# A change to a kernel

A Trainium2 kernel in raw Bass. Each change is traced through the code before it is run; then its result is given, and at the end why.

## The inputs

From the reference program:

~~~python
D_MODEL = 1024
BATCH = 1
SEQ = 256
DEPTH = 2
HEAD_DIM = 64
NSA_HEADS = 8
NSA_KV_GROUPS = 2
NSA_HPG = NSA_HEADS // NSA_KV_GROUPS
MOBA_HEADS = 8
CMP_STRIDE = 16
CMP_LEN = 2 * CMP_STRIDE
CMP_HIDDEN = 128
SEL_BLOCK = 64
SEL_TOPK = 16
WINDOW = 512
MOBA_BLOCK = 256
MOBA_TOPK = 3
Q_CHUNK = 128
ROPE_THETA = 10000.0
D_FF = -(-8 * D_MODEL // (3 * 256)) * 256
NEG = -1e30
FORCE_SCORE = 1e4
NSA_QW = NSA_HEADS * HEAD_DIM
NSA_KVW = NSA_KV_GROUPS * HEAD_DIM
NSA_GATEW = NSA_HEADS * 3
MOBA_W = MOBA_HEADS * HEAD_DIM
BRANCH_GATEW = 2 * D_MODEL
IN_SPLITS = (NSA_QW, NSA_KVW, NSA_KVW, NSA_KVW, NSA_KVW, NSA_KVW, NSA_KVW, NSA_GATEW, MOBA_W, MOBA_W, MOBA_W, BRANCH_GATEW)
IN_COLS = NSA_QW + 6 * NSA_KVW + NSA_GATEW + 3 * MOBA_W + BRANCH_GATEW
CHUNK = 64
Q_BLOCK = 128
MEM_LEN = 256
NORM_EPS = 1e-6
D_FF_2 = 2816
DIFF_HEADS = 4
DIFF_HEAD_DIM = 64
DIFF_V_DIM = 2 * DIFF_HEAD_DIM
SB_HEADS = 8
SB_HEAD_DIM = 64
A_QK_WIDTH = 2 * DIFF_HEADS * DIFF_HEAD_DIM
def setup_inputs(seed=0):
    out = dict(first_inputs(seed))
    for name, value in second_inputs(seed + 1).items():
        if name != "x":
            out[name + "_2"] = value
    return out
def setup_inputs(seed=0):
    import zlib
    import numpy as np
    out = dict(_drawn_inputs(seed))
    spreads = {}
    factors = {'norm_mix': 8.0,
     'norm_ffn': 5.013,
     'nsa_q_gain': 8.0,
     'nsa_k_gain': 8.0,
     'nsa_cmp_pe': 3.975,
     'moba_q_gain': 8.0,
     'moba_k_gain': 8.0,
     'ffn_norm_2': 3.946,
     'mix_norm_2': 3.044,
     'diff_q_norm_2': 7.067,
     'diff_k_norm_2': 7.668,
     'diff_subln_2': 7.844,
     'mla_q_norm_2': 8.0,
     'mla_kv_norm_2': 8.0,
     'mla_qk_norm_q_2': 8.0,
     'mla_qk_norm_k_2': 8.0,
     'xm_norm_2': 8.0,
     'xm_mem_norm_2': 8.0,
     'xm_q_norm_2': 8.0,
     'xm_k_norm_2': 8.0}
    for name, (base, spread) in spreads.items():
        noise = np.random.default_rng([zlib.crc32(name.encode()), seed]).standard_normal(out[name].shape)
        drawn = base * np.exp(spread * noise) if base else spread * noise
        out[name] = __import__('jax').numpy.asarray(drawn.astype(out[name].dtype))
    for name, factor in factors.items():
        out[name] = (out[name] * factor).astype(out[name].dtype)
    return out
~~~

## The kernel

This version passes the check below. Parts that the changes do not touch are left out, as marked.

~~~python
from contextlib import ExitStack
import numpy as np
import concourse.bass as bass
from concourse import mybir
ALU = mybir.AluOpType
ACT = mybir.ActivationFunctionType
AX = mybir.AxisListType
F32 = mybir.dt.float32
F32R = mybir.dt.float32r
I32 = mybir.dt.int32
BF16 = mybir.dt.bfloat16
P = 128
D, S, L = 1024, 256, 2
DC = D // P
TT = S // P
# ... lines 16 to 40 left out
HEADS, LAG, UNITS = 24, 2, 2
ATT, FILL, SIDE, ROTATING = (0, 1), (2, 3), (6, 7), (0, 1, 2, 3, 4, 5)
# ... lines 43 to 62 left out
    out, at = {}, 0
# ... lines 64 to 74 left out
    def sig(self, name, *keys, by=1):
        n = self.count[name] = self.count.get(name, 0) + by
        for key in keys:
            assert key not in self.marks, key
            self.marks[key] = (name, n)
        self.last[name.split("_")[0]] = (name, n)
        return self.sems(name), by
    def at(self, key):
        if self.known is None:
            return self.sems("dve_step"), 1
        name, n = self.known[0][key]
        return self.sems(name), n
# ... lines 87 to 89 left out
    def bank(self, key):
        return 0 if self.known is None else self.known[1][key]
# ... lines 92 to 180 left out
def build(nc, w, known):
# ... lines 182 to 188 left out
    with ExitStack() as ctx:
# ... lines 190 to 196 left out
        tally = Tally(sems, known)
        sig, at, own = tally.sig, tally.at, tally.own
# ... lines 199 to 206 left out
        sq = sb("sq", [P, 2, 512])
# ... lines 208 to 224 left out
        ss = sb("ss", [P, 4, 8])
        rs = sb("rs", [P, 4, 8])
# ... lines 227 to 235 left out
        rcol = sb("rcol", [P, 4, TT])
# ... lines 237 to 242 left out
        _, hid_hl = overlay(("gap1", [P, 6144], F32), ("hid_hl", [P, 2, FC, S], F32R))
        _, lat_hl, _, mem_hl = overlay(("gap2", [P, 6144], F32), ("lat_hl", [P, 2, 6, S], F32R),
                                       ("gap3", [P, 5120], F32),
                                       ("mem_hl", [P, 2, DC, S], F32R))
        (y_mix,) = overlay(("y_mix", [P, 2, YL], F32R))
        _, y_ab = overlay(("gap4", [P, 6144], F32), ("y_ab", [P, 2, DC, S], F32R))
        _, y_x0, _, y_x1 = overlay(("gap5", [P, 8192], F32), ("y_x0", [P, 2, 4, S], F32R),
                                   ("gap6", [P, 2048], F32), ("y_x1", [P, 2, 4, S], F32R))
        y_x = (y_x0, y_x1)
        _, ukv_even = overlay(("gap7", [P, 16384], F32), ("ukv_even", [P, 2, UKV], F32R))
# ... lines 253 to 257 left out
        psum = ctx.enter_context(nc.psum_tensor("psum", [P, 8, 512], F32))
# ... lines 259 to 267 left out
        ident, ones, tri = con("ident"), con("ones"), con("tri")
# ... lines 269 to 294 left out
            def until(self, key, ahead=0, **how):
                last = n = panel_no[key]
                while ahead and n + 1 < len(panels):
                    n += 1
                    if panels[n][1] == "split":
                        last = n
                        ahead -= 1
                while self.next <= last:
                    name, kind, _ = panels[self.next]
                    if kind == "split":
                        self.one(name, **how)
                    elif kind == "ada" and self.ada is not None:
                        self.ada(name)
                    self.next += 1
# ... lines 309 to 329 left out
        squares = tok[:, 4096:6144].rearrange("p (c s) -> p c s", s=S)
# ... lines 331 to 354 left out
        def by_token(a):
            return a[:, 0:2 * 4].rearrange("p (t n) -> p t n", t=TT)
        mem = feat[:, 4096:6144].rearrange("p (c s) -> p c s", s=S)
        q_sq = squares[:, 0:4, :]
        q_factor = sums[:, 16:32, :].rearrange("p a t -> p (a t)").rearrange(
            "p (t n) -> p t n", t=TT)
        kv_x = [a.rearrange("p (t n) -> p t n", t=TT) for a in (feat[:, 6144:8192], tok[:, 0:2048])]
        x_t = [a.rearrange("p (a j s) -> p a j s", a=2, s=S)
# ... lines 363 to 461 left out
        before = dict(SEQ)
        after = {prev: st for st, prev in SEQ}
        after[prev] = None
# ... lines 465 to 538 left out
        def _(act):
# ... lines 540 to 555 left out
            def stats(st, src, dst, chunks, width, ready, prior, meanwhile):
# ... lines 557 to 563 left out
                act.wait_ge(*at(("full", ("stats", st))))
# ... lines 565 to 587 left out
            n_sq = [0]
            def evacuate(job, out, parts=(), scale=None, to=sq):
# ... lines 590 to 598 left out
                for i, (c0, n, width, key) in enumerate(parts):
                    k = n_sq[0]
                    n_sq[0] += 1
                    if k >= 2:
                        act.wait_ge(*at(("sq read", k - 2)))
# ... lines 604 to 608 left out
            def column_rstd(key, i, width, scaled=False):
                if scaled:
                    act.wait_ge(*at(("variance", key)))
                    src = vcol[:]
                else:
                    act.wait_ge(*at(("full", ("stats", key))))
# ... lines 615 to 658 left out
            def rsqrts(squared):
                for k, n, width in squared:
                    act.wait_ge(*at(("sq read", k)))
                    rsqrt(rs[:, k % 4, 0:n], ss[:, k % 4, 0:n], width, "act_rs", ("rs", k))
            def copies(job, dst, scale=None):
                act.wait_ge(*at(("full", job)))
                shape = dst.shape
                src = psum[0:shape[0], tally.bank(job), :]
                n = 1
                for d in shape[1:]:
                    n *= d
                src = src[:, 0:n]
                if len(shape) == 3:
                    src = src.rearrange("p (a b) -> p a b", b=shape[2])
                kw = {} if scale is None else {"scale": scale}
                run(dst, src, ACT.Copy, "act_copied", ("copied", job), ("free", job), **kw)
            def y_copies(job, c, to):
                act.wait_ge(*at(("full", job)))
                run(to[:, 0, c:c + 2, :], psum[:, tally.bank(job), :].rearrange(
                    "p (a b) -> p a b", b=S), ACT.Copy, "act_hi", ("y hi", job))
# ... lines 679 to 735 left out
            def first_block(l):
# ... lines 737 to 774 left out
                base = n_att[0]
                n_att[0] += HEADS
                more = beside(l)
                for i in range(HEADS + LAG + 1):
# ... lines 779 to 784 left out
                    if i == 0:
# ... lines 786 to 789 left out
                        act.wait_ge(*at(("sq read", k - 2)))
# ... lines 791 to 795 left out
                        act.wait_ge(*at(("sq read", k)))
# ... lines 797 to 836 left out
            def ffn(f):
                st = ("ffn", f)
                if plain(st):
                    splits.until((("up", f), 0, 1), 1)
                    act.wait_ge(*at(("full", ("stats", st))))
# ... lines 842 to 875 left out
            def diff_mixer():
# ... lines 877 to 915 left out
                base = n_att[0]
                n_att[0] += len(heads)
                more = beside()
# ... lines 919 to 938 left out
                more = kv_beside(0)
                for i in range(11):
# ... lines 941 to 956 left out
                    if i == 2:
                        for t in range(TT):
                            act.wait_ge(*at(("subln squares", t)))
# ... lines 960 to 977 left out
            def mla_mixer():
# ... lines 979 to 1007 left out
                def q_out(i):
# ... lines 1009 to 1011 left out
                    act.wait_ge(*at(("sq read", k - (2 if i else 1))))
# ... lines 1013 to 1022 left out
                def kv_up_out(i):
                    k = n_sq[0]
                    n_sq[0] += 1
                    act.wait_ge(*at(("column done", "latk")))
                    if i:
                        act.wait_ge(*at(("sq read", k - 2)))
                    both_t = []
                    for t in range(TT):
                        job, scale = (("ukv", i), t), rcol[:, 3, t:t + 1]
                        b = psum[:, tally.bank(job), :].rearrange("p (h n) -> p h n", n=P)
                        act.wait_ge(*at(("full", job)))
                        run(k_sq[:, 256 * t:256 * t + 256].rearrange("p (h n) -> p h n", n=HD),
                            b[:, :, 0:HD], ACT.Square, "act_sq", *([("sq", k)] if t else []),
# ... lines 1036 to 1038 left out
                        both_t.append((t, job, b, scale))
                    for t, job, b, scale in both_t:
                        run(mla_v[:, t, 4 * i:4 * i + 4, :], b[:, :, HD:P], ACT.Copy,
                            "act_step", ("mla v", i, t), ("free", job), scale=scale)
                    rsqrts([(k, 2 * 4, MQ)])
                def turned_in(g):
                    for j in range(2):
                        copies(("tr mla", 1, 2 * g + j), mla_t[0:MQ, g % 2, 1, 2 * j:2 * j + 2, :])
# ... lines 1047 to 1055 left out
                base = n_att[0]
                n_att[0] += len(heads)
                for i in range(len(heads) + LAG + 1):
                    if LAG <= i < len(heads) + LAG:
                        turned_copy(heads[i - LAG], base + i - LAG)
                    if i < len(heads):
                        exps(heads[i], base + i, heads[i]["n"])
# ... lines 1063 to 1078 left out
                    if i == 10:
                        turned_in(3)
                        splits.until((("wout", 3), 0, 1))
                    if i == 15:
                        for j in range(2):
                            y_copies(("tr y", "mla", j), 2 * j, y_ab)
                mixer_out(1, "mla", y_ab)
            def cross(l):
# ... lines 1087 to 1093 stand in the diff
                    act.wait_ge(*at(("full", job)))
                    run(x_t[l][:, 0, 2 * j:2 * j + 2, :], b, ACT.Copy, "act_copied",
# ... lines 1096 to 1109 stand in the diff
                for i in range(len(heads) + LAG + 1):
                    if LAG <= i < len(heads) + LAG:
# ... lines 1112 to 1124 stand in the diff
                first_block(l)
                ffn(l)
            for l in range(L):
                ffn(2 + 2 * l)
                (diff_mixer, mla_mixer)[l]()
                cross(l)
                ffn(3 + 2 * l)
        @block.tensor
        def _(pe):
            holder, opened = {}, {}
            whole = {st for st, _ in SEQ}
            def open_bank(key, pool=ROTATING):
                bank = min(pool, key=lambda b: opened.get(b, -1))
                if bank in holder:
                    pe.wait_ge(*at(("free", holder[bank])))
                holder[bank], opened[bank] = key, len(tally.banks)
                tally.banks[key] = bank
                return psum[:, bank, :]
            def open_pair(key):
                first = min((0, 2, 4), key=lambda b: max(opened.get(b, -1), opened.get(b + 1, -1)))
                for bank in (first, first + 1):
                    if bank in holder:
                        pe.wait_ge(*at(("free", holder[bank])))
# ... lines 1148 to 1150 left out
            def early_stats(st):
                def product_of_sum():
                    b = open_bank(("stats", st))
                    pe.wait_ge(*at(("squares sum", st)))
                    pe.matmul(b[:, 0:S], ones, squares[:, 0, :], start=True, stop=False,
                              skip_group_check=True)
                return product_of_sum
            def warm(n, out=None):
                out = psum[:, 7, 256:512] if out is None else out
# ... lines 1160 to 1162 left out
            def stats(st, sq_t, chunks, first=0, b=None):
                b = open_bank(("stats", st)) if b is None else b
                for c in range(first, chunks):
                    pe.wait_ge(*at(("squares", st, c)))
                    mm = pe.matmul(b[:, 0:S], ones, sq_t[:, c, :], start=c == 0,
                                   stop=c == DC - 1 or c == chunks - 1, skip_group_check=True)
                mm.then_inc(*sig("pe_stats", *([] if chunks < DC and first == 0 and st in whole
                                               else [("full", ("stats", st))])))
# ... lines 1171 to 1193 left out
            def whole_of(steps):
                for _ in steps:
                    pass
            def advance(steps, n):
                for _ in range(n):
                    next(steps, None)
            def row_stats(st):
                b = open_bank(("stats", st), SIDE)
                pe.wait_ge(*at(("squares sum", st)))
                pe.matmul(b[:, 0:S], ones, squares[:, 0, :], start=True, stop=False,
                          skip_group_check=True)
                stats(st, squares, DC, 4, b)
            def column_stats(key, chunks):
                b = open_bank(("stats", key), SIDE)
                for t in range(TT):
                    for n, (a, ready) in enumerate(chunks):
                        if t == 0:
                            pe.wait_ge(*at(ready))
                        mm = pe.matmul(b[:, t:t + 1], a[:, P * t:P * t + P], ones[:, 0:1],
                                       start=n == 0, stop=n == len(chunks) - 1)
                mm.then_inc(*sig("pe_stats", ("full", ("stats", key))))
            def x_squares(st):
                return [(squares[:, 0, :], ("squares sum", st))] + [
                    (squares[:, c, :], ("squares", st, c)) for c in range(4, DC)]
            def tokens_out(*args, **how):
                whole_of(tokens_steps(*args, **how))
            def features_out(*args, **how):
                whole_of(features_steps(*args, **how))
            def tokens_steps(name, g, depths, width, pieces, src, ready=None, pool=ROTATING):
                banks = [[open_bank(job(t), pool) for t in range(TT)] for _, _, job in pieces]
                k0 = 0
                for n, depth in enumerate(depths):
# ... lines 1226 to 1228 left out
                    for k in range(depth):
                        if ready is not None:
# ... lines 1231 to 1244 left out
            def features_steps(name, g, depths, width, jobs, src, ready=None, before_last=None,
                               pool=ROTATING, apart=False, wide=0, lazy=False):
                banks = {}
                def bank_of(j):
                    if j not in banks:
                        banks[j] = open_pair(jobs[j]) if j < wide else open_bank(jobs[j], pool)
                    return banks[j]
                if not wide and not lazy:
                    for j in range(len(jobs)):
                        bank_of(j)
                mid = None
                if before_last is not None:
                    mid = before_last()
                k0 = 0
                for n, depth in enumerate(depths):
                    key = (name, g, n)
                    hl = [part(key, i, depth, width) for i in range(2)]
                    pe.wait_ge(*at(("lo", key)))
                    order = [(k, m) for k in range(depth) for m in range(2 * len(jobs))]
# ... lines 1264 to 1270 stand in the diff
                            mid()
                        if ready is not None and k > seen:
                            pe.wait_ge(*at(ready(k0 + k)))
                            seen = k
                        c = P * m if name[0] != "up" else 256 * (m % 2) + P * (m // 2)
                        last = n == len(depths) - 1 and k == depth - 1
                        wt = [a[:, k, c:c + P] for a in hl]
# ... lines 1278 to 1284 left out
                        done = k == depth - 1 and m == 2 * len(jobs) - 1
                        keys = ([("full", jobs[m // 2])] * (last and m % 2 == 1) +
# ... lines 1287 to 1289 left out
                        if m == 2 * len(jobs) - 1:
                            yield
                    k0 += depth
            def plain_out(st, depths, src, ready=None, then=None, between=None):
                for g in range(2):
                    jobs = [(st, 2 * g + i) for i in range(2)]
                    if g == 1 and between is not None:
                        between()
                    features_out(st, g, depths, 512, jobs, src,
# ... lines 1299 to 1301 left out
                                 (lambda: early_stats(then)) if g == 1 and then is not None
                                 else None, apart=g == 1)
                if then is not None:
                    stats(then, squares, DC, 4, psum[:, tally.banks[("stats", then)], :])
                    warm(WARM_NORM if then[0] != "cross" else 0)
            def transposes(job, inputs, ready=(), pool=ROTATING):
                b = open_bank(job, pool)
# ... lines 1309 to 1320 left out
            def open_outs(st, banks):
                for bank in banks:
                    open_bank(("out", st, bank), (bank,))
            def head_steps(heads, scores_need=None, weighted_need=None):
                base = n_att[0]
                n_att[0] += len(heads)
                def scores(i):
# ... lines 1328 to 1331 left out
                    b = open_bank(job, ATT)
# ... lines 1333 to 1346 left out
                def weighted(i):
# ... lines 1348 to 1358 left out
                    mm.then_inc(*sig("pe_out", ("pv", base + i), *(
# ... lines 1360 to 1419 left out
            def first_block(l):
# ... lines 1421 to 1475 left out
                more = beside(l)
# ... lines 1477 to 1484 left out
                for i in range(HEADS + LAG + 1):
# ... lines 1486 to 1525 left out
                    if i == 8:
                        for j in range(2):
                            transposes(("tr mq", l, j),
# ... lines 1529 to 1531 left out
                                       [("head", l, "mq", t) for t in range(TT)], SIDE)
# ... lines 1533 to 1539 left out
                    if i == 21:
                        for j in range(2):
                            transposes(("tr y", l, 0, j),
                                       [y[:, 0, t, P * (2 * j + a):P * (2 * j + a) + P]
                                        for a in range(2) for t in range(TT)],
                                       [("y", ("win", l))], SIDE)
                    if i == 24:
                        moba_turn(l, 0)
                    if i in ADA_AT and pending:
                        ada_cols(*pending.pop(0), SIDE if i < 10 else (4, 5))
                whole_of(more)
                moba_turn(l, 1)
                for g in range(2):
                    features_out(("w_up_moba", l), g, (4,), 512,
# ... lines 1554 to 1556 left out
                plain_out(("wout", l), (4, 4), h, lambda k: ("merged", l, k), ("ffn", l))
            def ffn(f):
                st = ("ffn", f)
                pending = list(ADA_GROUPS.get(st, ()))
                for i in range(FC // 2):
                    steps = features_steps(("up", f), i, (4, 4), 512,
                                           [("ffn", f, 2 * i + j) for j in range(2)], h,
                                           (lambda k: ("h", st, k)) if i == 0 else None, wide=2 if i else 0)
                    if i == 0 and plain(st):
                        advance(steps, 4)
                        row_stats(st)
                    whole_of(steps)
                    if pending and i >= 2 and i % 2 == 0:
                        ada_cols(*pending.pop(0), SIDE)
                def two_more():
                    for group in pending[0:2]:
                        ada_cols(*group, SIDE)
# ... lines 1574 to 1576 left out
                for group in pending[2:]:
                    ada_cols(*group, SIDE)
# ... lines 1579 to 1584 left out
            def mixer_out(l, name, src, ready):
                jobs = [(("wout", 2 + l), q) for q in range(4)]
                steps = features_steps(("wout", 2 + l), 0, (4, 4), 512, jobs[0:2], src,
                                       lambda k: ("y lo", ("tr y", name, k // 2)))
                advance(steps, 4)
                y_transposes(name, (2, 3), ready, SIDE)
                whole_of(steps)
                features_out(("wout", 2 + l), 1, (4, 4), 512, jobs[2:4], src, apart=True)
            def kv_steps(l):
                for g in range(2):
# ... lines 1595 to 1601 stand in the diff
                    b = open_bank("qk gain", SIDE)
                    pe.wait_ge(*at("qk gain row"))
                    pe.matmul(b[0:MQ, 0:1], rot[0:1, 1, 0:MQ], ones[0:1, 0:1], start=True,
                              stop=True).then_inc(*sig("pe_stats", ("full", "qk gain")))
                def abin(i, ready=None, pool=ROTATING):
                    return tokens_steps("abin", i, (4, 4), 512,
                                        [(0, 512, lambda t: (("abin", i), t))], h, ready, pool=pool)
                steps = abin(0, lambda k: ("h", st, k))
                advance(steps, 4)
                column_stats(st, x_squares(st))
                gain_column()
                whole_of(steps)
                whole_of(abin(1))
# ... lines 1615 to 1623 left out
                advance(steps, 5)
                turn_in(0, SIDE)
                whole_of(steps)
                turn_in(1, SIDE)
                def beside():
                    for i in (3, 4, 5):
                        yield from abin(i, pool=FILL)
                more = beside()
# ... lines 1632 to 1635 left out
                for i in range(8 + LAG + 1):
                    if i < 8:
                        scores(i)
                    if LAG <= i < 8 + LAG:
                        turn(i - LAG)
                    if i > LAG:
                        weighted(i - LAG - 1)
                    advance(more, beside_diff(i))
                    if i == 0:
                        column_stats("mem", [(mem_sq[:, 0, :], ("squares sum", "mem"))])
                    if i == 8:
                        turn_in(2, ATT)
                    if i == 9:
                        turn_in(3, ATT)
                pe.wait_ge(*at(("copied", ("tr ab", 3, 1))))
                stick = ATT + SIDE
                more = kv_steps(0)
                zq, zk = ab_t[:, 2], ab_t[:, 3]
                for i in range(11):
                    if i < 8:
                        b = open_bank(("z", i), stick)
# ... lines 1657 to 1689 left out
            def mla_mixer():
# ... lines 1691 to 1731 left out
                for i in range(MH + LAG + 1):
                    if i < MH:
                        scores(i)
                    if LAG <= i < MH + LAG:
                        turn(i - LAG)
                    if i > LAG:
                        weighted(i - LAG - 1)
# ... lines 1739 to 1742 left out
                    if i == 3:
                        whole_of(up_q(2, beside))
                    if i == 4:
                        whole_of(up_kv(2, beside))
                    if i == 5:
                        turn_in(0, 2, beside)
                        last_q = up_q(3, beside)
                        advance(last_q, 2)
                    if i == 6:
                        turn_in(1, 2, beside)
                        whole_of(last_q)
                    if i == 7:
                        whole_of(up_kv(3, beside))
                    if i == 9:
                        turn_in(0, 3, FILL)
                    if i == 10:
                        turn_in(1, 3, FILL)
# ... lines 1760 to 1762 left out
            def latents_and_rotated(between):
                latents, rotated = open_bank(("dkv", 0)), open_bank("krope t")
# ... lines 1765 to 1780 left out
                                     c == 0, c == DC - 1)
                        keys = ([("full", "krope t")] * (c == DC - 1) + [("used", key)] * (k == 3))
                        if keys:
                            mm.then_inc(*sig("pe_features", *keys))
            def cross(l):
                st = ("cross", l)
                steps = features_steps(("xq", l), 0, (4, 4), 512, [(("xq", l), j) for j in range(2)],
# ... lines 1788 to 1836 stand in the diff
            for l in range(L):
                ffn(2 + 2 * l)
                (diff_mixer, mla_mixer)[l]()
                cross(l)
                ffn(3 + 2 * l)
        @block.vector
        def _(dve):
            def tt(out, a, b, op, name="dve_step", *keys):
                dve.tensor_tensor(out, a, b, op).then_inc(*sig(name, *keys))
            def ts(out, a, s1, s2, op0, op1, name="dve_step", *keys):
                if s2 is None:
# ... lines 1848 to 1850 left out
            def stt(out, a, s, b, op0, op1, name="dve_step", *keys, **kw):
                dve.scalar_tensor_tensor(out=out, in0=a, scalar=s, in1=b, op0=op0, op1=op1,
                                         **kw).then_inc(*sig(name, *keys))
            def settle():
                dve.wait_ge(*own("dve"))
            def over(a, n, width):
                return a.unsqueeze(2).broadcast_to([a.shape[0], n, width])
            def refine(r, half, t):
# ... lines 1859 to 1862 left out
                stt(r, t, 1.5, r, ALU.add, ALU.mult)
# ... lines 1864 to 1879 left out
            def ada_add(key):
# ... lines 1881 to 1883 left out
                if half == 0 and ada_before(l, i) is not None:
                    dve.wait_ge(*at(("full", ("ada", *ada_before(l, i)))))
                for k in range(4):
# ... lines 1887 to 1891 left out
                    else:
                        stt(acc, v[:, k, :], c, acc, ALU.mult, ALU.add, "dve_ada", *keys)
            splits = Splits(split, ada_add)
            def norm(st, chunks, gain, dst, src, shift, first, g=0, vectors=None):
                dve.wait_ge(*at(("ln", st)))
                job = ("stats", st)
# ... lines 1898 to 1909 left out
                for c in range(chunks + 1):
                    apart = vectors is not None and c == 4
# ... lines 1912 to 1928 left out
            n_sq = [0]
            def head_sums(n, width, rows_=P, plus=None, of=sq):
                k = n_sq[0]
                n_sq[0] += 1
                dve.wait_ge(*at(("sq", k)))
                if k >= 4:
                    dve.wait_ge(*at(("rs", k - 4)))
# ... lines 1936 to 1998 left out
            def refine_heads(k, n, width, rows_=P):
                dve.wait_ge(*at(("rs", k)))
                half, t = small[0:rows_, 0, 0:n], small[0:rows_, 1, 0:n]
                ts(half, ss[0:rows_, k % 4, 0:n], -0.5 / width, -0.5 * EPS, ALU.mult, ALU.add)
                refine(rs[0:rows_, k % 4, 0:n], half, t)
# ... lines 2004 to 2036 left out
            def y_lo(job, c, to):
                dve.wait_ge(*at(("y hi", job)))
                tt(to[:, 1, c:c + 2, :], psum[:, tally.bank(job), :].rearrange(
                    "p (a b) -> p a b", b=S), to[:, 0, c:c + 2, :].bitcast(F32), ALU.subtract,
                   "dve_lo", ("y lo", job), ("free", job))
            def x_update(st, gate, depth, take=()):
                nxt = after[st]
                def early_sum():
                    dve.wait_ge(*at(("squares", nxt, 3)))
# ... lines 2046 to 2137 left out
            def first_block(l):
# ... lines 2139 to 2186 left out
                for i in ORDER:
                    splits.until((("win", l), i, 1), 2)
                    ks = [head_sums(n, HD) for t in range(TT) for _, _, n, _ in per[i]]
# ... lines 2190 to 2263 left out
                base = len(att_log)
                more = beside()
# ... lines 2266 to 2369 left out
            def gated(f, i, times=None):
                if i < FC:
# ... lines 2372 to 2384 left out
                    elif times is None:
                        dve.tensor_copy(out, src).then_inc(*sig("dve_freed", *sums_))
# ... lines 2387 to 2436 left out
            def kv_beside(l):
                ks = []
# ... lines 2439 to 2448 left out
            def diff_mixer():
# ... lines 2450 to 2458 left out
                dve.tensor_copy(rot[0:1, 1, HD:MQ], ones[0:1, 0:MR]).then_inc(
# ... lines 2460 to 2466 left out
                for i in range(2):
                    splits.until(("abin", i, 1), 2)
                    ks = [head_sums(8, HD) for t in range(TT)]
# ... lines 2470 to 2477 left out
                def mem_sum():
                    dve.wait_ge(*at(("squares", "mem", DC - 1)))
# ... lines 2480 to 2497 left out
                more = beside()
# ... lines 2499 to 2543 left out
                def difference_normed():
                    for t, (one, two) in enumerate(maps):
                        dve.wait_ge(*at(("subln rs", t)))
# ... lines 2547 to 2554 left out
                more = kv_beside(0)
# ... lines 2556 to 2612 left out
            def mla_mixer():
# ... lines 2614 to 2616 left out
                def latents(name, job, chunks):
                    dve.wait_ge(*at(("squares", name, chunks[-1])))
# ... lines 2619 to 2647 left out
                def rotated():
                    dve.wait_ge(*at(("krope sq", 1)))
# ... lines 2650 to 2655 left out
                def next_sums():
                    k = n_sq[0]
                    n_sq[0] += 1
                    dve.wait_ge(*at(("sq", k)))
                    dve.wait_ge(*at(("rs", k - 4)))
# ... lines 2661 to 2674 left out
                def k_head(i):
                    k = next_sums()
                    each = ss[:, k % 4, 0:2 * 4]
                    dve.tensor_reduce(each, k_sq.rearrange("p (h d) -> p h d", d=HD), AX.X,
                                      ALU.add).then_inc(*sig("dve_ss"))
# ... lines 2680 to 2690 left out
                    tt(raw_k[:, :, :, HD:MQ],
                       krope[:, :, 0, :].unsqueeze(2).broadcast_to([P, TT, 4, MR]),
                       r.broadcast_to([P, TT, 4, MR]), ALU.mult, "dve_head", ("mla head", 1, i))
                def turned_in(g):
                    for j in range(2):
                        job = ("tr mla", 0, 2 * g + j)
                        dve.wait_ge(*at(("full", job)))
                        ts(mla_t[0:MQ, g % 2, 0, 2 * j:2 * j + 2, :].rearrange(
                            "p h s -> p (h s)"), psum[0:MQ, tally.bank(job), :], qk_gain[:],
                           None, ALU.mult, None, "dve_freed", ("copied", job), ("free", job))
# ... lines 2701 to 2706 left out
                def part_out(i, pv):
# ... lines 2708 to 2712 left out
                    for t in range(TT):
                        bank = 4 + 2 * i + t
                        tt(y[:, i, t, :].rearrange("p (h d) -> p h d", d=MV),
                           psum[:, bank, :].rearrange("p (h d) -> p h d", d=MV),
                           over(wt[:, t, 8 * i:8 * i + 8], 8, MV), ALU.mult, "dve_y",
                           ("free", ("out", ("mla", 0), bank)), *([("y", f"mla {i}")] if t else []))
                heads = loop_heads(("mla", 0))
                base = len(att_log)
                for i in range(len(heads) + LAG + 1):
# ... lines 2722 to 2743 left out
                    if i == 11:
                        part_out(0, base + 7)
                    if i == 12:
                        splits.until((("wout", 3), 0, 1))
                    if i == 15:
                        for j in range(2):
                            y_lo(("tr y", "mla", j), 2 * j, y_ab)
                part_out(1, base + 15)
                mixer_out(1, "mla", y_ab)
            def cross(l):
# ... lines 2754 to 2778 stand in the diff
                    dve.reciprocal(wt[:, :, 2 * j:2 * j + 2], sums[:, 2 * j:2 * j + 2, :].rearrange(
                        "p h t -> p t h")).then_inc(*sig("dve_step"))
                    settle()
                    for t in range(TT):
                        tt(y[:, 0, t, S * j:S * j + S].rearrange("p (h d) -> p h d", d=P),
                           psum[:, 4 + 2 * j + t, 0:S].rearrange("p (h d) -> p h d", d=P),
                           over(wt[:, t, 2 * j:2 * j + 2], 2, P), ALU.mult, "dve_y",
                           ("free", ("out", st, 4 + 2 * j + t)), *([("y", st, j)] if t else []))
                heads = loop_heads(st)
                base = len(att_log)
# ... lines 2789 to 2803 stand in the diff
                first_block(l)
                ffn(l)
            for l in range(L):
                plain_ffn(2 + 2 * l)
                (diff_mixer, mla_mixer)[l]()
                cross(l)
                plain_ffn(3 + 2 * l)
# ... lines 2811 to 2815 left out
def shape_constants():
# ... lines 2817 to 2825 left out
    parts = {
        "ident": np.eye(P), "ones": np.ones((P, P)), "tri": (q > k).astype(np.float64),
# ... lines 2828 to 2833 left out
    for name, width in (("", HD), ("r", MR)):
# ... lines 2835 to 2838 left out
        if width == HD:
            parts["inv"] = np.broadcast_to(inv, (P, 32))
# ... lines 2841 to 2862 left out
    for _ in range(2):
# ... lines 2864 to 2872 left out
~~~

## The check

Each version is built for the chip and then run in the instruction-level simulator with its race detector on. The run must end, and the outputs must be finite and agree with the reference within bounds. A version can fail by a data race, a semaphore race, a deadlock, NaN or inf, wrong values, a read of memory that it has not written, or a refusal by the build. The simulator fills memory that was never written with NaN and refuses most reads of bytes that still belong to an earlier tile.

## Change 1, to the kernel above

~~~diff
--- before.py
+++ after.py
@@ -1087,7 +1087,8 @@
                 st = ("cross", l)
                 splits.until((("xq", l), 0, 1), 1)
                 column_rstd(st, 0, D)
-                splits.until((("xq", l), 0, 1), 2)
+                for j in range(2):
+                    copies(("tr x", l, j), x_t[l][:, 1, 2 * j:2 * j + 2, :])
                 for j in range(2):
                     job = (("xq", l), j)
                     b = psum[:, tally.bank(job), :].rearrange("p (a s) -> p a s", s=S)
@@ -1096,14 +1097,12 @@
                         ("copied", job), scale=col("xm_q_norm_2", l))
                     run(q_sq[:, 2 * j:2 * j + 2, :], b, ACT.Square, "act_squares",
                         ("squares", ("q", l), j), ("free", job))
+                ks = []
                 for j in range(2):
-                    copies(("tr x", l, j), x_t[l][:, 1, 2 * j:2 * j + 2, :])
-                k = n_sq[0]
-                n_sq[0] += 1
-                rsqrts([(k, 8, P)])
+                    ks.append(n_sq[0])
+                    n_sq[0] += 1
+                rsqrts([(ks[0], 4, P)])
                 more = kv_beside(1) if l == 0 else iter(())
-                for _ in range(4):
-                    next(more, None)
                 heads = loop_heads(st)
                 base = n_att[0]
                 n_att[0] += len(heads)
@@ -1112,13 +1111,17 @@
                         turned_copy(heads[i - LAG], base + i - LAG)
                     if i < len(heads):
                         exps(heads[i], base + i, heads[i]["n"])
+                    if i == 0:
+                        rsqrts([(ks[1], 4, P)])
+                    if i == 4 and l:
+                        splits.until((("wout", 4 + l), 1, 0))
                     for _ in range(2):
                         next(more, None)
                     if i == 5:
                         y_copies(("tr y", st, 0), 0, y_x[l])
+                y_copies(("tr y", st, 1), 2, y_x[l])
                 for _ in more:
                     pass
-                y_copies(("tr y", st, 1), 2, y_x[l])
                 splits.until((("wout", 4 + l), 1, 0))
                 raw_inputs(("ffn", 3 + 2 * l))
             for l in range(L):
@@ -1264,7 +1267,9 @@
                     if (wide or lazy) and (ready is None or name[0] == "ffnout"):
                         order.sort(key=lambda km: km[1] // 2)
                     if (apart or mid is not None) and n == len(depths) - 1:
-                        order.sort(key=lambda km: km[1])
+                        shared = 0 if apart is True else int(apart)
+                        order.sort(key=lambda km: (km[0] >= shared, km[1] if km[0] >= shared
+                                                   else km[0]))
                     seen = -1
                     for k, m in order:
                         if mid is not None and n == len(depths) - 1 and (k, m) == (0, 2):
@@ -1595,7 +1600,7 @@
                     yield from tokens_steps(("xkv", l), g, (4, 4), 512,
                                             [(0, 512, lambda t, g=g: ((("xkv", l), g), t))], mem_hl,
                                             (lambda k: ("h", ("mem", l), k)) if g == 0 else None,
-                                            pool=(4, 5) if l == 1 and g == 0 else FILL)
+                                            pool=SIDE if l == 1 and g == 0 else FILL)
             def diff_mixer():
                 st = ("mix", 2)
                 def gain_column():
@@ -1788,49 +1793,59 @@
                                        h, lambda k: ("h", st, k), apart=True)
                 advance(steps, 4)
                 column_stats(st, x_squares(st))
-                whole_of(steps)
                 for j in range(2):
                     transposes(("tr x", l, j),
                                [kv_x[l][:, t, P * (2 * j + i):P * (2 * j + i) + P]
                                 for i in range(2) for t in range(TT)],
                                [("cross head", l, 1, t) for t in range(TT)], SIDE)
+                whole_of(steps)
                 more = kv_steps(1) if l == 0 else iter(())
-                advance(more, 1)
-                b = open_bank(("stats", ("q", l)), SIDE)
-                for n in range(4):
-                    if n % 2 == 0:
-                        pe.wait_ge(*at(("squares", ("q", l), n // 2)))
+                def q_stats(j):
+                    b = open_bank(("stats", ("q", l, j)), SIDE)
+                    pe.wait_ge(*at(("squares", ("q", l), j)))
                     for t in range(TT):
-                        mm = pe.matmul(b[:, 4 * t + n:4 * t + n + 1], q_sq[:, n, P * t:P * t + P],
-                                       ones[:, 0:1], start=True, stop=True)
-                mm.then_inc(*sig("pe_stats", ("full", ("stats", ("q", l)))))
-                advance(more, 3)
+                        for n in range(2):
+                            mm = pe.matmul(b[:, 2 * t + n:2 * t + n + 1],
+                                           q_sq[:, 2 * j + n, P * t:P * t + P], ones[:, 0:1],
+                                           start=True, stop=True)
+                    mm.then_inc(*sig("pe_stats", ("full", ("stats", ("q", l, j)))))
                 def y_turn(j):
                     transposes(("tr y", st, j), [y[:, 0, t, P * (2 * j + i):P * (2 * j + i) + P]
                                                  for i in range(2) for t in range(TT)],
-                               [("y", st, j)], FILL)
+                               [("y", st, j)], ATT)
                 scores, turn, weighted = head_steps(
                     loop_heads(st), {0: [("copied", ("tr x", l, 1)), ("copied", (("xq", l), 0))],
                                      2: [("copied", (("xq", l), 1))]},
                     {0: ([("tok", ((("xkv", l), 1), 1))], (4, 5)), 2: ((), (6, 7))})
+                q_stats(0)
                 for i in range(4 + LAG + 1):
                     if i < 4:
                         scores(i)
+                    if i == 0:
+                        q_stats(1)
                     if LAG <= i < 4 + LAG:
                         turn(i - LAG)
                     if i > LAG:
                         weighted(i - LAG - 1)
-                    advance(more, 2)
+                    if i < 4 + LAG:
+                        advance(more, 2)
                     if i == 5:
                         y_turn(0)
-                whole_of(more)
+                if l == 0:
+                    advance(more, 3)
+                    y_turn(1)
+                    whole_of(more)
                 jobs = [(("wout", 4 + l), q) for q in range(4)]
                 steps = features_steps(("wout", 4 + l), 0, (4,), 512, jobs[0:2], y_x[l],
                                        lambda k: ("y lo", ("tr y", st, k // 2)))
+                others = features_steps(("wout", 4 + l), 1, (4,), 512, jobs[2:4], y_x[l],
+                                        apart=2 if l else True)
                 advance(steps, 2)
-                y_turn(1)
+                if l:
+                    y_turn(1)
+                    advance(others, 2)
                 whole_of(steps)
-                features_out(("wout", 4 + l), 1, (4,), 512, jobs[2:4], y_x[l], apart=True)
+                whole_of(others)
             for l in range(L):
                 first_block(l)
                 ffn(l)
@@ -2754,25 +2769,29 @@
                 st = ("cross", l)
                 splits.until((("xq", l), 0, 1), 1)
                 column_rstd(st, 0, D)
-                splits.until((("xq", l), 0, 1), 2)
-                k = n_sq[0]
-                n_sq[0] += 1
-                job = ("stats", ("q", l))
-                each = rcol[:, 0, :].unsqueeze(2).broadcast_to([P, TT, 4])
-                v, r = (a[:, k % 4, 0:8].rearrange("p (t n) -> p t n", t=TT) for a in (ss, rs))
-                dve.wait_ge(*at(("rs", k - 4)))
-                dve.wait_ge(*at(("full", job)))
-                settle()
-                tt(v, psum[:, tally.bank(job), 0:8].rearrange("p (t n) -> p t n", t=TT), each,
-                   ALU.mult, "dve_freed", ("free", job))
-                settle()
-                tt(v, v, each, ALU.mult, "dve_ss", ("sq read", k))
-                settle()
-                refine_heads(k, 8, P)
-                stt(q_factor[:, :, 0:4], r, -P ** -0.5, each, ALU.mult, ALU.mult)
+                each = rcol[:, 0, :].unsqueeze(2).broadcast_to([P, TT, 2])
+                def by_token(a):
+                    return a[:, 0:2 * TT].rearrange("p (t n) -> p t n", t=TT)
+                def variance(j):
+                    k = n_sq[0]
+                    n_sq[0] += 1
+                    job = ("stats", ("q", l, j))
+                    v = by_token(ss[:, k % 4, :])
+                    dve.wait_ge(*at(("rs", k - 4)))
+                    dve.wait_ge(*at(("full", job)))
+                    settle()
+                    tt(v, by_token(psum[:, tally.bank(job), :]), each, ALU.mult, "dve_freed",
+                       ("free", job))
+                    settle()
+                    tt(v, v, each, ALU.mult, "dve_ss", ("sq read", k))
+                    settle()
+                    return k
+                def factors(j, k):
+                    refine_heads(k, 2 * TT, P)
+                    stt(q_factor[:, :, 2 * j:2 * j + 2], by_token(rs[:, k % 4, :]), -P ** -0.5,
+                        each, ALU.mult, ALU.mult)
+                factors(0, variance(0))
                 more = kv_beside(1) if l == 0 else iter(())
-                for _ in range(4):
-                    next(more, None)
                 def pair_out(j, pv):
                     dve.wait_ge(*at(("pv", pv)))
                     settle()
@@ -2789,15 +2808,20 @@
                 for i in range(len(heads) + LAG + 1):
                     if i < len(heads):
                         masked(st, i, heads[i]["mask"], heads[i]["scale"])
-                    if i:
-                        for _ in range(2):
-                            next(more, None)
+                    if i == 0:
+                        k = variance(1)
+                    if i == 1:
+                        factors(1, k)
+                    for _ in range(2):
+                        next(more, None)
                     if i == 5:
+                        if l:
+                            splits.until((("wout", 4 + l), 1, 0))
                         pair_out(0, base + 1)
+                y_lo(("tr y", st, 0), 0, y_x[l])
+                pair_out(1, base + 3)
                 for _ in more:
                     pass
-                y_lo(("tr y", st, 0), 0, y_x[l])
-                pair_out(1, base + 3)
                 y_lo(("tr y", st, 1), 2, y_x[l])
                 x_update(("wout", 4 + l), lambda c: 1.0, 1)
             for l in range(L):
~~~

### Trace

1. Hunks in diff order.
- ACT `cross`: `copies(("tr x", l, j))` now precede the xq copies, and `until(..., 2)` is gone.
- ACT: one `rsqrts` of 8 becomes two of 4. The four early `next(more)` go, a `wout` split is added at i=4 for l=1, and the last `y_copies` moves up.
- PE `features_steps`: the sort takes an integer `apart`.
- PE `kv_steps`: the l=1, g=0 pool changes from (4,5) to SIDE (6,7).
- PE `cross`: `tr x` comes before the end of xq. `q_stats(j)` is in two parts, `y_turn` is in ATT, and the kv and `others` advances are rearranged.
- DVE `cross`: `variance`/`factors` are in halves. A `wout` split is added at i=5 for l=1, and `y_lo` and `pair_out(1)` precede the rest of kv.

2. Could moving `tr x` lock the start? PE's SIDE openings are stats on A, tr x 0 on B, tr x 1 on A, q0 on B, q1 on A. tr x 1 waits for the free of stats, which column_rstd gives on `("full", ("stats", st))` alone. ACT then copies tr x 0 and 1, which PE issues before the last four xq steps. q0 and q1 wait for those copies. Nothing here waits on a later item.

3. Could the early write of `x_t[l][:, 1]` hit live data? The `[:, 0]` half was already written on `full xq 0`, while `apart=True` leaves xq job 1 reading h, so the buffer is not h. The source `kv_x[l]` is guarded by `("cross head", l, 1, t)`. The definition's input list is left out.

4. Layout of the q statistics. For j=1, PE writes columns 2t+n (t, n in 0..1), so columns 0..3, from `q_sq[:, 2..3]`. DVE's local `by_token` takes 0:4 as (t n) with t=2: column 2t+n. `rsqrts` takes n=4 from `ss[:, k % 4, 0:4]`, `refine_heads(k, 4, P)` matches, and `factors(1)` writes q_factor columns 2..3. All shapes are [P,2,2], and there is one PSUM input per instruction.

5. Do ACT and DVE number k alike? ACT takes K and K+1 before `kv_beside` starts. DVE takes K in `variance(0)`, then K+1 at i=0 after `masked` and before the first `next(more)`, and generators run nothing until next. Both give kv K+2 onward. DVE waits `rs k-4` before reusing an `ss` slot, and ACT's rsqrt waits `sq read k`. An `evacuate` at K+2 waits on read K, which DVE signals after its older reads with `settle()` between. The numbering agrees.

6. Cycle around the second half? masked(0) needs scores(0), which needs xq 0 and tr x copied. PE then issues q_stats(1), variance(1) reads it, ACT rsqrts K+1 after exps(0), and DVE factors(1) comes after masked(1). masked(2) is the first to need columns 2..3. PE's scores(1) does not need the factors. Whether masked settles first is left out, but the old l=1 path also went from the `q_factor` write straight to masked.

7. Kv in SIDE for l=1 runs inside cross(0). PE i=0 opens 6 and 7 after q1, waiting for the frees from variance(0) and variance(1). Four k per depth and two depths give 8 steps, assuming one yield per k; two per trip finish g0 at i=3. Does turn use SIDE, and so lock at i=2? Its pool line is left out. In mla, `part_out(1)` uses banks 6 and 7, opened for heads 8..15 and freed only after `base + 15`, while turn(9) to turn(15) run. A SIDE turn would block there. FILL is excluded too: kv g1 held 2 and 3 through turns before. Turn is therefore clear of 6 and 7.

8. weighted(2) at PE i=5 opens 6 and 7 and needs g0 freed. PE has then made 10 kv steps. ACT can run into i=5, since turn(3) is already issued, for 11 nexts. DVE can do 11, before pair_out(0), which needs only weighted(1) from i=4. In the old code the block at weighted(0), i=3, had 10 PE steps, and ACT and DVE 11 nexts. The supply is the same, so the free arrives as before.

9. The tail for l=0. PE's loop makes 12 steps, then 3, so 15, and y_turn(1) needs pair_out(1). DVE reaches it after 14 nexts and y_lo 0. ACT gives y hi 0 after 12 nexts, and PE's y_turn(0) has been issued. Would DVE's nexts 13 or 14 ask for `full` of g1, which comes at step 16? The body of `kv_beside` is left out, so this stays the weak place. ACT copies tr y 1 before the rest of kv, and DVE finishes kv before y_lo 1, while PE finishes kv after y_turn(1) without needing y_lo 1. No printed cycle.

10. y_turn in ATT: `open_bank` waits for the holder's `free`. y_turn(0) follows turn(3) at i=5, and y_turn(1) takes the other bank, its free coming from ACT's copy of turn(3). No further score is issued before then.

11. The sort. `apart=True` gives shared 0 and False gives int 0, so the key is (True, m), the old order. With apart=2 and 4 jobs-halves the order is (0,m0..3), (1,m0..3), then m0 k2,k3, through m3 k3. Yields at m=3 come after k=0 and k=1, so `advance(others, 2)` stops before k=2. The interleaved prefix is the order of the ordinary non-apart groups, so two column halves in one bank are started as there. The last item is (3,3), which keeps `done` right.

12. `others` has no `ready`. Does it read y_x too early? k=0,1 are covered by PE's wait for y lo 0 in `advance(steps, 2)`. k=2,3 come after `whole_of(steps)`, which waits y lo 1. For l=1 its panel's hi is made by ACT at i=4 and its lo by DVE at i=5, before pair_out(0). For l=1, steps open 2 and 3 and others take 4 and 5, freed by pair_out(0).

13. Removed splits: for l=1, DVE's wout split stands at i=5. For l=0, `kv_beside` asks for its own panels in left-out lines, unchanged by the diff. y_x0 spans words 8192..10240 and mem_hl starts at 14336, so late kv reads are not overwritten.

14. No certain fault appears. The riskiest new access is kv g0 in banks 6 and 7 ahead of weighted(2), closed by `pe.wait_ge(*at(("free", holder[bank])))` with the counts of step 8. The remaining doubt is a deadlock through the hidden kv pacing of step 9. The forecast is a pass.

Verdict before the run: it passes the check (chance of passing: 80 in 100).

### Result

The version passed the check.

## Why change 1 passed

A near version deadlocked:

~~~text
DeadlockException: Deadlock detected!
simulate(): machine quiescent with 29 timeline(s) still parked — deadlock:
  core 0 I-13290: parked on SemWait { wait: SyncWait { sync_type: semaphore, id: 153, ant_name: Some("dve_y"), wait_mode: sem_ge_imm, wait_value: Some(28), wait_reg: None }, receive_overhead_ns: 29 }
  core 0 I-21657: parked on SemWait { wait: SyncWait { sync_type: semaphore, id: 129, ant_name: Some("act_hi"), wait_mode: sem_ge_imm, wait_value: Some(279), wait_reg: None }, receive_overhead_ns: 7 }
[cut]
~~~

From that version to this one:

~~~diff
--- before.py
+++ after.py
@@ -1120,7 +1120,7 @@
                     if i == 5:
                         y_copies(("tr y", st, 0), 0, y_x[l])
+                y_copies(("tr y", st, 1), 2, y_x[l])
                 for _ in more:
                     pass
-                y_copies(("tr y", st, 1), 2, y_x[l])
                 splits.until((("wout", 4 + l), 1, 0))
                 raw_inputs(("ffn", 3 + 2 * l))
@@ -2819,8 +2819,8 @@
                             splits.until((("wout", 4 + l), 1, 0))
                         pair_out(0, base + 1)
+                y_lo(("tr y", st, 0), 0, y_x[l])
+                pair_out(1, base + 3)
                 for _ in more:
                     pass
-                y_lo(("tr y", st, 0), 0, y_x[l])
-                pair_out(1, base + 3)
                 y_lo(("tr y", st, 1), 2, y_x[l])
                 x_update(("wout", 4 + l), lambda c: 1.0, 1)
~~~

The riskiest place is the tail of `cross(0)`. PE runs `advance(more, 3)`, then `y_turn(1)`, and only then `whole_of(more)`. Its loop made 12 kv steps, so 15 of 16 stand before `y_turn(1)`, which waits for `("y", st, 1)`. The total of 16 takes one yield per k in `tokens_steps`, whose yield lines are left out. Only `pair_out(1, base + 3)` signals that key, on `dve_y`.

The passing DVE code runs `y_lo(("tr y", st, 0), ...)` and `pair_out(1, base + 3)` before `for _ in more`. It has then taken 14 nexts and asks for nothing that PE makes after `y_turn(1)`.

In the near version DVE drained `more` first. The end of kv group 1 needs PE's sixteenth step, which stood behind `y_turn(1)`, which stood behind `pair_out(1)`: a cycle. The message fits: I-13290, parked on `dve_y` at 28, is likely PE in `y_turn(1)`. I-21657, parked on `act_hi` at 279, is likely DVE waiting for the high half of a weight panel that ACT splits at the end of its kv work, which itself lacks PE's last step; the message does not name the engines.

The ACT move alone does not appear to make or break this cycle, since PE's `y_turn(1)` needs no ACT kv work beyond that point; either move alone was not run.

The deciding rule comes from the code: each engine's program order, joined by semaphore waits, must contain no cycle.

On a chip. No chip run of this version is shown, and a pass in the simulator leaves that open.

The trace in hindsight. The forecast was right. Step 9 decided it: 12 + 3 = 15 PE steps, and `pair_out(1)` after 14 DVE nexts. The counts in step 11 and the offsets 8192, 10240 and 14336 in step 13 recount correctly.

Step 7 rests on left-out pool and opening lines. Its "turn(9) to turn(15)" holds only if banks 6 and 7 open before `weighted(8)`; in the printed loop `turn(9)` precedes `weighted(8)`, so an opening there leaves 10 to 15. The banks in step 12, "steps open 2 and 3", also follow from partly left-out openings.

The run settles, for the simulator, step 9's doubt over nexts 13 and 14 and step 6's over `masked` settling.

To carry over. When one engine's work is placed between the last steps of a generator that other engines drain beside it, check on each engine that the signal this work waits for comes before the drain that needs the remaining steps.
